# A change to a kernel

A Trainium2 kernel in raw Bass. Each change is traced through the code before it is run; then its result is given, and at the end why.

## The inputs

From the reference program:

~~~python
D_MODEL = 1024
BATCH = 1
SEQ = 256
DEPTH = 1
HEAD_DIM = 64
FOX_HEADS = 8
NSA_HEADS = 8
NSA_GROUPS = 2
NSA_HPG = NSA_HEADS // NSA_GROUPS
BRANCH_WIDTH = 512
N_BRANCH = 2
N_NSA_BRANCH = 3
ROPE_DIM = HEAD_DIM // 4
ROPE_THETA = 500000.0
Q_BLOCK = 128
CMP_LEN = 32
CMP_STRIDE = 16
CMP_HIDDEN = 2 * HEAD_DIM
SLC_LEN = 64
SLC_TOP = 16
WINDOW = 512
FORGET_BIAS_INIT = 4.0
FORCED_SCORE = 1e9
NEG_INF = -1e30
PEER_HEADS = 8
N_KEYS = 128
N_EXPERTS = N_KEYS * N_KEYS
PEER_QDIM = 256
PEER_TOPK = 16
PEER_CHUNK = 128
RMS_EPS = 1e-6
KV_WIDTH = NSA_GROUPS * HEAD_DIM
IN_SPLITS = (BRANCH_WIDTH, BRANCH_WIDTH, BRANCH_WIDTH, FOX_HEADS, BRANCH_WIDTH,
             KV_WIDTH, KV_WIDTH, KV_WIDTH, KV_WIDTH, KV_WIDTH, KV_WIDTH,
             NSA_HEADS * N_NSA_BRANCH, N_BRANCH * D_MODEL)
D_IN = sum(IN_SPLITS)
DELTA_HEAD_DIM = 128
DELTA_WIDTH = D_MODEL // 2
N_DELTA_HEADS = DELTA_WIDTH // DELTA_HEAD_DIM
SHORT_CONV = 5
CHUNK = 64
POOL_WINDOWS = (2, 4, 8, 16)
def setup_inputs(seed=0):
    out = dict(first_inputs(seed))
    for name, value in second_inputs(seed + 1).items():
        if name != "x":
            out[name + "_2"] = value
    return out
def setup_inputs(seed=0):
    import zlib
    import numpy as np
    out = dict(_drawn_inputs(seed))
    spreads = {}
    factors = {'norm_mix': 4.918,
     'fox_f_bias': 16.986,
     'nsa_cmp_pos': 7.747,
     'norm_ffn': 17.191,
     'norm_mix_w_2': 3.113,
     'head_norm_w_2': 5.809,
     'pool_scale_2': 4.03,
     'norm_ffn_w_2': 4.252,
     'norm_final_w_2': 8.081}
    for name, (base, spread) in spreads.items():
        noise = np.random.default_rng([zlib.crc32(name.encode()), seed]).standard_normal(out[name].shape)
        drawn = base * np.exp(spread * noise) if base else spread * noise
        out[name] = __import__('jax').numpy.asarray(drawn.astype(out[name].dtype))
    for name, factor in factors.items():
        out[name] = (out[name] * factor).astype(out[name].dtype)
    return out
~~~

## The kernel

This version passes the check below. Parts that the changes do not touch are left out, as marked.

~~~python
import concourse.bass as bass
from concourse import mybir
from contextlib import ExitStack
F32 = mybir.dt.float32
F32R = mybir.dt.float32r
U32 = mybir.dt.uint32
ALU = mybir.AluOpType
ACT = mybir.ActivationFunctionType
AX = mybir.AxisListType
P = 128
D = 1024
KB = D // P
S = 256
NT = S // P
# ... lines 15 to 20 left out
TOPK = 16
# ... lines 22 to 28 left out
    def __init__(self, eng, sem, n=0):
        self.eng, self.sem, self.n = eng, sem, n
# ... lines 31 to 58 left out
def build_kernel(nc, A, out):
    ctx = ExitStack()
    with ctx:
        def sb(stack, name, shape, dt=F32):
            return stack.enter_context(nc.sbuf_tensor(name, shape, dt))
        stage_sems = []
        def lasting_sem(name):
            return ctx.enter_context(nc.semaphore(name))
        def sem(name):
            stage_sems.append(nc.alloc_semaphore(name))
            return stage_sems[-1]
# ... lines 70 to 74 left out
        ident = sb(ctx, "ident", [P, P])
        h = sb(ctx, "h", [P, NT, D])
        gains = sb(ctx, "gains", [P, 4, KB])
        ss = sb(ctx, "ss", [P, 4])
        ps = ctx.enter_context(nc.psum_tensor("ps", [P, 8, BANK], F32))
        arena = sb(ctx, "arena", [P, NKEYS * S])
        hT = sb(ctx, "hT", [P, KB, S])
# ... lines 82 to 97 left out
        T.nc, T.A, T.ctx, T.sb, T.sem, T.link, T.ps = nc, A, ctx, sb, sem, link, ps
        T.chain_act, T.chain_dve = chain_act, chain_dve
        T.ident, T.h, T.gains, T.ss = ident, h, gains, ss
        T.out, T.arena = out, arena
        T.ring1_tile = ring1_tile
        T.ring1, T.ring2_sems, T.ring3_sems = ring1, ring2_sems, ring3_sems
        def stream1(g):
            return A["stream1"][g]
        T.stream1 = stream1
        def stream2(g):
            return A["stream2"][g]
        T.stream2 = stream2
        x_loaded = sem("x_loaded")
        with nc.Block() as block:
            @block.sync
            def _(sync):
                sync.dma_start(h[:, :, :], A["x"].rearrange("(t p) d -> p t d", p=P)).then_inc(x_loaded, 16)
                for g in range(RING1):
                    ring1.issue(sync, g, stream1(g))
            @block.scalar
            def _(act):
# ... lines 119 to 124 stand in the diff
        second = Carve(arena[:, RING2 * PW:])
        T.utok, T.pool_m, T.qkv = second(2, NT, 256), second(NT, 4, S), second(12, S)
        T.z = arena[:, 14 * PW:14 * PW + DHEADS * S].rearrange("p (h s) -> p h s", h=DHEADS)
        T.split_stack = ExitStack()
        split_tiles(T, T.split_stack, "first")
        mixer1(T)
        merge_and_peer(T)
        first.close()
        next_block()
        second_block(T)
def split_tiles(T, stack, name):
    r = lambda n, shape: stack.enter_context(T.nc.sbuf_tensor(f"{name}_{n}", [P, *shape], F32R))
    T.parts = r("h_parts", (2, KB, S))
    T.w_parts = r("w_parts", (2, 2, HW))
def front(T, name, gain, ring, g0, groups, small, refill, xs=None, late_gates=None):
# ... lines 140 to 146 stand in the diff
    per = 2 if ring is T.ring1 else 1
    n_split = sum(g[1] for g in groups if g[0] == "F")
    stack = ExitStack()
    if xs is None:
        xs = T.sb(stack, f"{name}_xs", [P, NT, D])
    def pieces_of(eng, body):
        done = 0
        for mode, pieces, dst, func in groups:
            loops = (pieces - 1) // 4 if per == 2 and pieces >= 8 else 0
            if loops:
                with eng.Fori(0, loops) as i:
# ... lines 158 to 160 left out
                body((mode, dst, func), p, done + p, 0)
            done += pieces
    def raw(u):
        if per == 2:
            return ring.piece(g0 + u).rearrange("p (k c) -> p k c", k=KB)
        return ring.piece(g0 + u // 2).rearrange("p (k c) -> p k c", k=KB)[:, :, (u % 2) * P:(u % 2 + 1) * P]
    parts_of = lambda u: [T.w_parts[:, u % 2, a, :].rearrange("p (k c) -> p k c", k=KB) for a in range(2)]
    with nc.Block() as block:
        @block.sync
        def _(sync):
# ... lines 171 to 178 stand in the diff
                ring.arrived(act, g0 + (u if per == 2 else u // 2), i)
                if u >= 2:
                    act.wait_ge(unit_done, i * 8 + (u - 1))
                nc.scalar.activation(parts_of(u)[0], raw(u), ACT.Copy).then_inc(w_high, 1)
            if n_split:
                split_high(0, 0)
# ... lines 185 to 196 stand in the diff
                if n + 1 < n_split:
                    split_high(2 * n + 2, i)
                    split_high(2 * n + 3, i)
                if mode == "F":
                    act.wait_ge(unit_done, i * 8 + 2 * (n + 1))
                else:
                    act.wait_ge(ring.used, g0 + per * (n + 1))
                nc.scalar.activation(dst[:, i * 4 + p, :], ps[:, n % 4, :], func).then_inc(bank_free, 1)
            pieces_of(act, body)
            if late_gates:
                late_gates[0](act, 0)
                late_gates[0](act, 1)
        @block.gpsimd
        def _(pool):
            if late_gates:
                late_gates[1](pool, 0)
                late_gates[1](pool, 1)
# ... lines 214 to 219 stand in the diff
            link(nc.vector.reciprocal(ss[:, 2:4], ss[:, 2:4]))
            for t in range(NT):
                nc.vector.tensor_scalar(xs[:, t, :], h[:, t, :], ss[:, 2 + t:3 + t], None, ALU.mult).then_inc(scaled, 1)
            def split_low(u, i):
# ... lines 224 to 233 stand in the diff
                                            ALU.subtract).then_inc(h_low, 1)
            def body(group, p, n, i):
                if n + 1 < n_split:
                    split_low(2 * n + 2, i)
                    split_low(2 * n + 3, i)
            pieces_of(dve, body)
        @block.tensor
        def _(pe):
            pe.wait_ge(scaled, NT)
            for b in range(TB):
# ... lines 244 to 258 stand in the diff
                        u = 2 * n + half
# ... lines 260 to 265 stand in the diff
                                if k == 0 and m == 0 and (per == 2 or half == 1):
                                    last.then_inc(ring.used, 1)
                        last.then_inc(unit_done, 1)
                        continue
                    if per == 2:
                        ring.arrived(pe, g, i)
                        w = raw(2 * n + half)
                        for t in range(NT):
                            at = t * S + half * P
                            for k in range(KB):
                                last = nc.tensor.matmul(ps[:, bank, at:at + P], hT[:, k, t * P:(t + 1) * P], w[:, k, :],
                                                        start=(k == 0), stop=(k == KB - 1))
                        last.then_inc(ring.used, 1)
                    else:
# ... lines 280 to 282 left out
                        for k in range(KB):
                            last = nc.tensor.matmul(ps[:, bank, half * S:(half + 1) * S], hT[:, k, half * P:(half + 1) * P],
# ... lines 285 to 298 left out
def mixer1(T):
    nc, A, ps, sem = T.nc, T.A, T.ps, T.sem
    stack = ExitStack()
    sb = lambda name, shape: T.sb(stack, name, shape)
    h, hT, ident, ring = T.h, T.hT, T.ident, T.ring1
# ... lines 304 to 326 left out
    def small(pe, done):
        pe.wait_ge(mix_consts, 16 * len(loads))
        for k in range(KB):
            nc.tensor.matmul(ps[:, 4, 0:S], small_w[:, k, 0:P], hT[:, k, :], start=(k == 0), stop=(k == KB - 1))
        for t in range(NT):
            for k in range(KB):
                last = nc.tensor.matmul(ps[:, 5, t * 24:(t + 1) * 24], hT[:, k, t * P:(t + 1) * P],
# ... lines 334 to 349 left out
    front(T, "mix", 0, ring, 0, [("F", 9, pieces(proj, 0, 9), ACT.Copy),
                                 ("T", 3, vdst, ACT.Copy)], small, refill, xs=T.arena[:, 20 * D:22 * D].rearrange("p (t d) -> p t d", t=NT), late_gates=(gate_split_high, gate_split_low))
# ... lines 352 to 385 left out
    with nc.Block() as block:
# ... lines 387 to 395 left out
        def _(pe):
# ... lines 397 to 431 left out
            for j in range(2):
                pe.wait_ge(hsum_ready, j + 1)
                for grp in range(2):
                    for par in range(2):
                        at = 64 * grp + 32 * par
                        last = nc.tensor.matmul(ps[:, 4 + j, 16 * grp:16 * grp + NCMP], hsum[:, j, :],
                                                ident[:, at:at + NCMP], start=(par == 0), stop=(par == 1))
# ... lines 439 to 454 left out
        def _(act):
# ... lines 456 to 460 left out
            link(nc.scalar.activation(ft[:, 2, :], ft[:, 2, :], ACT.Exp, scale=-1.0))
# ... lines 462 to 477 left out
        def _(dve):
            link = T.link(dve, "dve", T.chain_dve)
            nc.vector.memset(kb[:, :, :, NCMP:], 0.0).then_inc(kb_ready, 1)
            for j in range(2):
                tok = proj[:, KC + j, :].rearrange("p (a b) -> p a b", b=16)
                for lh in range(2):
                    nc.vector.tensor_tensor(
# ... lines 485 to 487 left out
                        ALU.add).then_inc(kb_ready, 1)
            nc.vector.tensor_scalar(ft[:, 0, :], ps[:, 4, 0:S], fbias[:, 0:1], None, ALU.add).then_inc(fz_ready, 1)
# ... lines 490 to 495 left out
            for j in range(4):
# ... lines 497 to 503 left out
                link(nc.vector.tensor_tensor(proj[:, b:b + 2, :], proj[:, b:b + 2, :], tmp, ALU.add))
            dve.wait_ge(fe_ready, 1)
            link(nc.vector.tensor_tensor(ft[:, 3, :], ft[:, 1, :], ft[:, 2, :], ALU.subtract))
            link(nc.vector.tensor_tensor_scan(clog[:, 0, :], ones_row[:, :], ft[:, 3, :], 0.0, ALU.mult, ALU.add))
# ... lines 508 to 517 left out
            link(nc.vector.tensor_tensor(kcmp[:, :, :], kcmp[:, :, :], kc_raw[:, :, :], ALU.add))
# ... lines 519 to 521 left out
def attention(T, stack, proj, vtok, gates, clog, kcmp, vcmp, causal, mask_cmp, sel8,
              gate_split_high, gate_split_low, gate_unit, gate_keep, gate_keep_late):
    nc, A, ps, sem = T.nc, T.A, T.ps, T.sem
    ring = T.ring1
    yT = T.carve(2, 4, S)
    LB = 3
# ... lines 528 to 544 left out
    with nc.Block() as block:
# ... lines 546 to 554 left out
        def _(pe):
# ... lines 556 to 579 left out
            def transposes(n):
# ... lines 581 to 585 left out
                for q in range(4):
                    for b in range(blocks):
# ... lines 588 to 590 left out
                        last = nc.tensor.transpose(at, lg[:, n % LB, q, cols], T.ident[:, :])
# ... lines 592 to 614 left out
        def _(dve):
            link = T.link(dve, "dve", T.chain_dve)
            def mask_max(n):
# ... lines 618 to 627 left out
                nc.vector.tensor_tensor(quad(x), sc(n)[:, :, :, 0:w],
                                        m.unsqueeze(1).unsqueeze(1).broadcast_to([P, 2, 2, w]), ALU.add).then_inc(masked, 1)
# ... lines 630 to 652 left out
        def _(act):
            def exps(n):
# ... lines 655 to 657 left out
                for q in range(4):
                    x = lg[:, n % LB, q, 0:w]
                    nc.scalar.activation(x, x, ACT.Exp, bias=stat[:, n % LB, 1, q:q + 1], scale=SCALE,
                                         accum_out=stat[:, n % LB, 2, q:q + 1]).then_inc(exp_done, 1)
# ... lines 662 to 689 left out
    T.yT, T.proj = yT, proj
def merge_and_peer(T):
    nc, A, ps, sem, ring = T.nc, T.A, T.ps, T.sem, T.ring1
    h, hT, ident = T.h, T.hT, T.ident
# ... lines 694 to 720 left out
    xs = sc[:, 1, :, :].rearrange("p (t k) c -> p t (k c)", t=NT)
# ... lines 722 to 726 left out
    gain = T.sb(stack, "ffn_gain", [P, D])
# ... lines 728 to 735 left out
    slot_of += [block16(13), block16(11), hT[:, :, :].rearrange("p k s -> p (k s)")]
# ... lines 737 to 746 left out
    uses, turn, before = {}, [], []
# ... lines 748 to 761 left out
    squares_done, mean_done, root_done, scaled, bank_ready, h_act, h_dve, h_high, h_low = (sem(f"ffn_{n}") for n in (
        "squares", "mean", "root", "scaled", "bank_ready", "h_act", "h_dve", "h_high", "h_low"))
# ... lines 764 to 770 left out
    row_ready, gain2_loaded, second_loaded, fin_h, fin_g, fin_sq, fin_part, fin_mean, fin_root, fin_inv = (sem(f"mid_{n}") for n in (
        "row", "gain", "second_loaded", "h", "g", "sq", "part", "mean", "root", "inv"))
# ... lines 773 to 781 left out
    with nc.Block() as block:
        @block.sync
        def _(sync):
            for i in range(2):
                sync.dma_start(subk[:, HEADS * i:HEADS * (i + 1), :], A["subkeys"][:, i]).then_inc(subk_loaded, 16)
            sync.dma_start(gain[:, :], A["norm_ffn"]).then_inc(peer_consts, 16)
# ... lines 788 to 797 left out
            sync.dma_start(gain[:, :], A["norm_final"]).then_inc(gain2_loaded, 16)
# ... lines 799 to 812 left out
        def _(pool):
            for u in range(UNITS):
                pool.wait_ge(idx_ready, u + 1)
                for k in range(TOPK):
# ... lines 817 to 821 left out
                    elif place_of(n) > AFTER_OUT:
                        pool.wait_ge(q0_ps, 4)
                        pool.wait_ge(h_low, 2)
# ... lines 825 to 832 left out
        def _(pe):
# ... lines 834 to 857 left out
            def transposes(t):
                for b in range(2):
                    pe.wait_ge(scaled, 2 * t + b + 1)
                    for k in range(4):
                        last = nc.tensor.transpose(ps[:, 2 * t + b, k * P:(k + 1) * P], xs[:, t, (4 * b + k) * P:(4 * b + k + 1) * P],
                                                   ident[:, :])
                    last.then_inc(bank_ready, 1)
            def first_queries(hd):
                for b in range(2):
                    pe.wait_ge((h_act, h_dve)[b], 4)
                    for c in range(2):
                        for k in range(4 * b, 4 * b + 4):
                            last = nc.tensor.matmul(ps[:, 2 + 4 * hd + c, 0:P], first_wq[hd][:, c, k, :], hT[:, k, tok(0)],
# ... lines 871 to 878 left out
            def second_queries(hd):
                for c in range(2):
                    for k in range(KB):
                        last = nc.tensor.matmul(ps[:, 6 + hd, c * P:(c + 1) * P], first_wq[hd][:, c, k, :], hT[:, k, tok(1)],
# ... lines 883 to 923 left out
            def second_transposes(t):
                for b in range(2):
                    pe.wait_ge(fin_scaled, 2 * t + b + 1)
                    for k in range(4):
                        last = nc.tensor.transpose(ps[:, 4 * t + b, k * P:(k + 1) * P], xs2[t][:, (4 * b + k) * P:(4 * b + k + 1) * P],
                                                   ident[:, :])
# ... lines 930 to 955 left out
            for j in range(QUADS):
# ... lines 957 to 959 left out
                if j == 1:
                    pe.wait_ge(h_low, 2)
# ... lines 962 to 996 left out
        def _(act):
# ... lines 998 to 1000 left out
            nc.scalar.activation(ssq[:, 12:13], ident[:, 0:1], ACT.Sqrt)
            def squares(t, b):
                act.wait_ge(res_done, 2 * t + b + 1)
                cols = slice(b * BANK, (b + 1) * BANK)
                nc.scalar.activation(xs[:, t, cols], h[:, t, cols], ACT.Square,
                                     accum_out=ssq[:, 2 * t + b:2 * t + b + 1]).then_inc(squares_done, 1)
            def root(t):
                act.wait_ge(mean_done, t + 1)
                nc.scalar.activation(ssq[:, 8 + t:9 + t], ssq[:, 6 + t:7 + t], ACT.Sqrt).then_inc(root_done, 1)
            def evacuate(t):
                act.wait_ge(bank_ready, 2 * t + 1)
                for k in range(4):
                    nc.scalar.activation(hT[:, k, tok(t)], ps[:, 2 * t, k * P:(k + 1) * P], ACT.Copy,
                                         scale=T.gains[:, 1, k:k + 1]).then_inc(h_act, 1)
# ... lines 1015 to 1028 left out
            def parts_high(t):
                act.wait_ge(h_act, 4 * (t + 1))
                act.wait_ge(h_dve, 4 * (t + 1))
                nc.scalar.activation(T.parts[:, 0, :, tok(t)], hT[:, :, tok(t)], ACT.Copy).then_inc(h_high, 1)
# ... lines 1033 to 1044 left out
            def weights(u):
                act.wait_ge(max_ready, u + 1)
                nc.scalar.activation(expw[:, u % 3, :], top[:, u % 2, :], ACT.Exp, bias=low_max[:, u % 3, 0:1],
                                     accum_out=expsum[:, u % 3, 0:1]).then_inc(exp_done, 1)
            def second_root(t):
                act.wait_ge(fin_mean, t + 1)
                nc.scalar.activation(fss[:, t, 6:8], fss[:, t, 4:6], ACT.Sqrt).then_inc(fin_root, 1)
            def second_evacuate(t):
                act.wait_ge(fin_bank, 2 * t + 1)
                for k in range(4):
                    nc.scalar.activation(hT[:, k, tok(t)], ps[:, 4 * t, k * P:(k + 1) * P], ACT.Copy,
                                         scale=T.gains[:, 2, k:k + 1]).then_inc(fin_act, 1)
            def second_high(t):
                for b in range(2):
                    act.wait_ge((fin_act, fin_dve)[b], 4 * (t + 1))
                    four = slice(4 * b, 4 * b + 4)
                    nc.scalar.activation(T.parts[:, 0, four, tok(t)], hT[:, four, tok(t)], ACT.Copy).then_inc(fin_high, 1)
# ... lines 1062 to 1066 left out
            def coefficients(i):
# ... lines 1068 to 1072 left out
                for n in range(n0, n0 + size):
                    if n >= DIAGS:
                        act.wait_ge(slot_free, n - DIAGS + 1)
                    nc.scalar.activation(diag[:, n % DIAGS, :], ident[:, :], ACT.Copy,
                                         scale=coef[:, u % 2, n % TOPK:n % TOPK + 1]).then_inc(diag_ready, 1)
# ... lines 1078 to 1096 left out
            for j in range(1, QUADS):
# ... lines 1098 to 1136 left out
                if j == QUADS // NT + 2:
                    act.wait_ge(fin_h, 1)
                    nc.scalar.activation(xs2[0], h[:, 0, :], ACT.Square, accum_out=fss[:, 0, 0:1]).then_inc(fin_sq, 1)
                if j == QUADS // NT + 3:
                    act.wait_ge(fin_g, 1)
                    act.wait_ge(fin_sq, 1)
                    nc.scalar.activation(xs2[0], gained[0], ACT.Square, accum_out=fss[:, 0, 1:2]).then_inc(fin_sq, 1)
# ... lines 1144 to 1152 left out
            for b in range(2):
                cols = slice(b * BANK, (b + 1) * BANK)
                act.wait_ge(fin_h, 2 + b)
                nc.scalar.activation(xs2[1][:, cols], h[:, 1, cols], ACT.Square, accum_out=fss[:, 1, b:b + 1]).then_inc(fin_sq, 1)
                if b == 0:
                    act.wait_ge(fin_g, 2)
                    act.wait_ge(fin_sq, 3)
                    nc.scalar.activation(xs2[1][:, cols], gained[1][:, cols], ACT.Square, accum_out=fss[:, 1, 2:3]).then_inc(fin_sq, 1)
# ... lines 1161 to 1163 left out
            nc.scalar.activation(h[:, 1, :], gained[1], ACT.Copy, scale=fss[:, 1, 8:9]).then_inc(fin_row, 1)
# ... lines 1165 to 1172 left out
        def _(dve):
            link = T.link(dve, "dve", T.chain_dve)
            for c in range(4):
# ... lines 1176 to 1182 left out
                nc.vector.tensor_tensor(merged[:, 2 * c:2 * c + 2, :].rearrange("p b s -> p (b s)"),
                                        mt[:, c % 2, 0, :], mt[:, c % 2, 1, :], ALU.add).then_inc(merge_ready, 1)
            def residual(t, b):
# ... lines 1186 to 1190 left out
                nc.vector.tensor_tensor(x, x, ps[:, 4 + 2 * t + b, :], ALU.add).then_inc(res_done, 1)
            def mean(t):
                dve.wait_ge(squares_done, 2 * t + 1)
                link(nc.vector.tensor_scalar(ssq[:, 4 + t:5 + t], ssq[:, 2 * t:2 * t + 1], 1.0 / D, EPS, ALU.mult, ALU.add))
                dve.wait_ge(squares_done, 2 * t + 2)
                nc.vector.scalar_tensor_tensor(ssq[:, 6 + t:7 + t], ssq[:, 2 * t + 1:2 * t + 2], 1.0 / D, ssq[:, 4 + t:5 + t],
                                               ALU.mult, ALU.add).then_inc(mean_done, 1)
            def scale(t):
                dve.wait_ge(root_done, t + 1)
                link(nc.vector.reciprocal(ssq[:, 10 + t:11 + t], ssq[:, 8 + t:9 + t]))
                for b in range(2):
                    cols = slice(b * BANK, (b + 1) * BANK)
                    nc.vector.tensor_scalar(xs[:, t, cols], h[:, t, cols], ssq[:, 10 + t:11 + t], None, ALU.mult).then_inc(scaled, 1)
            def evacuate(t):
                dve.wait_ge(bank_ready, 2 * t + 2)
                for k in range(4):
                    nc.vector.tensor_scalar(hT[:, 4 + k, tok(t)], ps[:, 2 * t + 1, k * P:(k + 1) * P], T.gains[:, 1, 4 + k:5 + k], None,
                                            ALU.mult).then_inc(h_dve, 1)
            def parts_low(t):
                dve.wait_ge(h_high, t + 1)
                nc.vector.tensor_tensor(T.parts[:, 1, :, tok(t)], hT[:, :, tok(t)], T.parts[:, 0, :, tok(t)].bitcast(F32),
                                        ALU.subtract).then_inc(h_low, 1)
            def split_low(u):
                dve.wait_ge(w_high, u - 3)
                high, low = parts_of(u)
                nc.vector.tensor_tensor(low, raw(u), high.bitcast(F32), ALU.subtract).then_inc(w_low, 1)
            def token_row(t):
                nc.vector.scalar_tensor_tensor(xrow(t), h[:, t, :], ssq[:, 10 + t:11 + t], gain[:, :], ALU.mult,
# ... lines 1219 to 1237 left out
            def pairs(u):
# ... lines 1239 to 1241 left out
                link(nc.vector.tensor_tensor(cand[:, :, :], v16[:, 0, :].unsqueeze(2).broadcast_to([P, TOPK, TOPK]),
                                             v16[:, 1, :].unsqueeze(1).broadcast_to([P, TOPK, TOPK]), ALU.add))
# ... lines 1244 to 1254 left out
            def experts_of(u):
# ... lines 1256 to 1260 left out
                nc.vector.scalar_tensor_tensor(idx[:, u % 3, :], i12[:, 0, :], float(NKEYS), i12[:, 1, :],
                                               ALU.mult, ALU.add).then_inc(idx_ready, 1)
            def dots(i):
                j, n0, size = groups[i]
                for n in range(n0, n0 + size):
                    u, k = n // TOPK, n % TOPK
                    dve.wait_ge(landed[place_of(n)], 16 * turn[n])
                    nc.vector.tensor_tensor_reduce(slot(n)[:, 0:D], slot(n)[:, 0:D], xrow(j // (QUADS // NT)), 1.0, 0.0,
                                                   ALU.mult, ALU.add, act_in[:, u % 2, k:k + 1]).then_inc(dot_done, 1)
# ... lines 1270 to 1285 left out
            def second_evacuate(t):
                dve.wait_ge(fin_bank, 2 * t + 2)
                for k in range(4):
                    nc.vector.tensor_scalar(hT[:, 4 + k, tok(t)], ps[:, 4 * t + 1, k * P:(k + 1) * P], T.gains[:, 2, 4 + k:5 + k], None,
                                            ALU.mult).then_inc(fin_dve, 1)
            def second_low(t):
                for b in range(2):
                    dve.wait_ge(fin_high, 2 * t + b + 1)
                    four = slice(4 * b, 4 * b + 4)
                    nc.vector.tensor_tensor(T.parts[:, 1, four, tok(t)], hT[:, four, tok(t)], T.parts[:, 0, four, tok(t)].bitcast(F32),
# ... lines 1296 to 1304 left out
            scale(0)
# ... lines 1306 to 1323 left out
            scale(1)
            split_low(4)
            split_low(5)
# ... lines 1327 to 1333 left out
            for j in range(1, QUADS):
                for n, i in enumerate(of_quad(j)):
# ... lines 1336 to 1343 left out
                    if n == 0 and j == QUADS // NT + 1:
                        dve.wait_ge(slot_free, FIRST)
                        nc.vector.tensor_tensor(h[:, 0, :], h[:, 0, :], ps[:, 4:6, :].rearrange("p b d -> p (b d)"), ALU.add).then_inc(fin_h, 1)
                    if n == 0 and j == QUADS // NT + 2:
                        dve.wait_ge(gain2_loaded, 16)
                        dve.wait_ge(fin_h, 1)
                        nc.vector.tensor_tensor(gained[0], h[:, 0, :], gain[:, :], ALU.mult).then_inc(fin_g, 1)
                    if n == 0 and j == QUADS // NT + 4:
                        dve.wait_ge(fin_sq, 2)
                        nc.vector.tensor_scalar(fss[:, 0, 2:3], fss[:, 0, 1:2], 1.0 / D, None, ALU.mult).then_inc(fin_part, 1)
                        link(nc.vector.tensor_scalar(fss[:, 0, 4:5], fss[:, 0, 0:1], 1.0 / D, EPS, ALU.mult, ALU.add))
                        dve.wait_ge(fin_part, 1)
                        nc.vector.scalar_tensor_tensor(fss[:, 0, 5:6], fss[:, 0, 4:5], EPS, fss[:, 0, 2:3], ALU.mult, ALU.add).then_inc(fin_mean, 1)
# ... lines 1357 to 1366 left out
                    if (j, n) in low_at:
                        split_low(low_at[j, n])
                    weigh(i)
            for b in range(2):
# ... lines 1371 to 1375 left out
                nc.vector.tensor_tensor(h[:, 1, cols], h[:, 1, cols], ps[:, 6 + b, :], ALU.add).then_inc(fin_h, 1)
                dve.wait_ge(fin_h, 2 + b)
                nc.vector.tensor_tensor(gained[1][:, cols], h[:, 1, cols], gain[:, cols], ALU.mult).then_inc(fin_g, 1)
# ... lines 1379 to 1381 left out
            link(nc.vector.tensor_tensor_reduce(xs2[1][:, 0:BANK], gained[1][:, right], gained[1][:, right], 1.0, 0.0,
                                                ALU.mult, ALU.add, fss[:, 1, 3:4]))
            link(nc.vector.tensor_scalar(fss[:, 1, 2:3], fss[:, 1, 2:3], 1.0 / D, None, ALU.mult))
            link(nc.vector.tensor_scalar(fss[:, 1, 0:1], fss[:, 1, 0:1], 1.0 / D, EPS, ALU.mult, ALU.add))
            dve.wait_ge(fin_sq, 5)
            link(nc.vector.scalar_tensor_tensor(fss[:, 1, 4:5], fss[:, 1, 1:2], 1.0 / D, fss[:, 1, 0:1], ALU.mult, ALU.add))
            link(nc.vector.scalar_tensor_tensor(fss[:, 1, 2:3], fss[:, 1, 4:5], EPS, fss[:, 1, 2:3], ALU.mult, ALU.add))
            nc.vector.scalar_tensor_tensor(fss[:, 1, 5:6], fss[:, 1, 3:4], 1.0 / D, fss[:, 1, 2:3], ALU.mult, ALU.add).then_inc(fin_mean, 1)
# ... lines 1390 to 1435 left out
def second_block(T):
    nc, A, ps, sem = T.nc, T.A, T.ps, T.sem
    h, hT, ident = T.h, T.hT, T.ident
    ring = T.ring2
    high = T.arena[:, RING2 * PW:]
    T.expert_ring = ExpertRing(T.arena, *T.ring3_sems)
# ... lines 1442 to 1467 left out
    T.low = T.sb(stack, "low", [P, 4 * PW])
# ... lines 1469 to 1481 left out
    pool_ps, pool_sb, pool2_ps, g_in, g_exp, al_exp, a_in = (sem(f"pl_{n}") for n in ("ps", "sb", "ps2", "g_in", "g_exp", "al_exp", "a_in"))
    with nc.Block() as block:
# ... lines 1484 to 1488 left out
        def _(act):
            link = T.link(act, "act", T.chain_act)
            for b in range(12):
                nc.scalar.activation(part(b // 4)[:, b % 4, :], qkv[:, b, :], ACT.Copy, scale=conv_w[:, b, 2:3]).then_inc(centre, 1)
# ... lines 1493 to 1502 left out
            for i in range(2):
                act.wait_ge(ss_sb, i + 1)
                nc.scalar.activation(rs[:, 8 * i:8 * i + 8], rs[:, 8 * i:8 * i + 8], ACT.Sqrt, scale=(float(DK), 1.0)[i]).then_inc(root, 1)
# ... lines 1506 to 1510 left out
            link(nc.scalar.activation(abr[:, 1, :, :, :], abr[:, 1, :, :, :], ACT.Exp, scale=-1.0))
# ... lines 1512 to 1522 left out
            for i in range(4):
                nc.scalar.activation(oT[:, 4 + i, :], ps[:, 2 + i // 2, (i % 2) * S:(i % 2 + 1) * S], ACT.Copy, scale=pool_scale[:, i:i + 1])
        @block.vector
        def _(dve):
            link = T.link(dve, "dve", T.chain_dve)
            def convolve(i, blocks, done):
                for tap in (0, 1, 3, 4):
                    off = tap - 2
                    lo, hi = max(0, -off), min(S, S - off)
                    for b in blocks:
                        y = part(i)[:, b % 4, lo:hi]
                        last = nc.vector.scalar_tensor_tensor(y, qkv[:, b, lo + off:hi + off], conv_w[:, b, tap:tap + 1], y,
                                                              ALU.mult, ALU.add)
# ... lines 1536 to 1545 left out
            nc.vector.tensor_tensor(abr[:, 0, :, :, :], abr[:, 0, :, :, :], dtb, ALU.add).then_inc(g_in, 1)
# ... lines 1547 to 1554 left out
            for i in range(2):
                dve.wait_ge(ss_ps, i + 1)
                nc.vector.tensor_scalar(rs[:, eight(i)], ps[:, (7, 0)[i], eight(i)], EPS, None, ALU.add).then_inc(ss_sb, 1)
            for i in range(2):
                dve.wait_ge(root, i + 1)
                link(nc.vector.reciprocal(rs[:, eight(i)], rs[:, eight(i)]))
                nc.vector.tensor_tensor(diag[:, eight(i), :], ident[:, :].unsqueeze(1).broadcast_to([P, 8, P]),
# ... lines 1562 to 1569 left out
            link(nc.vector.scalar_tensor_tensor(abr[:, 2, :, :, :], abr[:, 0, :, :, :], 0.0, abr[:, 1, :, :, :], ALU.max, ALU.add))
# ... lines 1571 to 1577 left out
        def _(pe):
            for t in range(NT):
                for k in range(KB):
                    last = nc.tensor.matmul(ps[:, 4, t * 16:(t + 1) * 16], hT[:, k, t * P:(t + 1) * P], ab_w[:, k, :],
                                            start=(k == 0), stop=(k == KB - 1))
            last.then_inc(ab_ps, 1)
            def token_input(n, t):
                w = ring.piece(8 + n).rearrange("p (k c) -> p k c", k=KB)
                for k in range(KB):
                    last = nc.tensor.matmul(ps[:, 2 + n, t * S:(t + 1) * S], hT[:, k, t * P:(t + 1) * P], w[:, k, :],
# ... lines 1588 to 1621 left out
            for b in range(2):
                for hd in range(DHEADS):
                    last = nc.tensor.transpose(ps[:, 4 + b, hd * P:(hd + 1) * P], qkT[:, 1, hd, b * P:(b + 1) * P], ident[:, :])
# ... lines 1625 to 1630 left out
            for b in range(2):
                for hd in range(DHEADS):
                    last = nc.tensor.transpose(ps[:, 6 + b, hd * P:(hd + 1) * P], vT[:, hd, b * P:(b + 1) * P], ident[:, :])
                last.then_inc(kv_ps, 1)
    delta(T, stack, z, oT, masks, inc, inc_own, decay_mask, eye_own, same_chunk, ones, head_norm, tok2, qkT, beta, g_)
def delta(T, stack, z, oT, masks, inc, inc_own, decay_mask, eye_own, same_chunk, ones, head_norm, tok2, qkT, beta, g_):
    nc, A, ps, sem = T.nc, T.A, T.ps, T.sem
    h, ident, ring = T.h, T.ident, T.ring2
# ... lines 1639 to 1660 left out
    with nc.Block() as block:
        @block.vector
        def _(dve):
# ... lines 1664 to 1675 left out
            for d in range(2):
# ... lines 1677 to 1680 left out
                nc.vector.scalar_tensor_tensor(rows, rows, 0.0, decay_mask[:, d, :].unsqueeze(1).broadcast_to([P, NT * DHEADS, CH]),
                                               ALU.min, ALU.add).then_inc(d2_in, 1)
# ... lines 1683 to 1752 left out
    with nc.Block() as block:
# ... lines 1754 to 1802 left out
        def _(act):
            for n in range(4, STEPS):
# ... lines 1805 to 1808 left out
                for u in range(2 * (n - 4), min(2 * (n - 4) + 2, 2 * NU)):
                    dst, by = ((kdec, scal[:, 2, :]), (kb_, scal[:, 3, :]))[u // NU]
                    v = u % NU
                    nc.scalar.activation(dst[:, v, :], tok2[:, 0, v // 8, v % 4, :], ACT.Copy, scale=by[:, v:v + 1])
# ... lines 1813 to 1846 left out
    with nc.Block() as block:
        @block.tensor
        def _(pe):
# ... lines 1850 to 1914 left out
            for n, t in enumerate((1, 0)):
                pe.wait_ge(on_r, n + 1)
                for hd in range(DHEADS):
                    last = nc.tensor.transpose(ps[:, t, hd * P:(hd + 1) * P], od[:, 0, t, hd, :], ident[:, :])
                last.then_inc(on_ps, 1)
        @block.vector
        def _(dve):
# ... lines 1922 to 1926 left out
            def add_sides(st, d):
# ... lines 1928 to 1930 left out
                nc.vector.tensor_tensor(od[cols, 0, t, :, :], od[cols, 1 - d, t, :, :], bank4(4 + d)[cols], ALU.add).then_inc(o_sum, 1)
            for st in range(4):
# ... lines 1933 to 1944 left out
                for n, d, c, u0, cols, t, half in both:
# ... lines 1946 to 1950 left out
                    else:
                        dve.wait_ge(s_sb, n - 1)
                        for q in range(4):
                            last = nc.vector.scalar_tensor_tensor(state[st + 1][:, d, q, :], state[st][:, d, q, :],
                                                                  egl[:, t, d, half, q:q + 1], bank4(6 + d)[:, q, :], ALU.mult, ALU.add)
# ... lines 1956 to 1964 left out
            nc.vector.tensor_scalar(orn[:, :, :], orn[:, :, :], 1.0 / DK, EPS, ALU.mult, ALU.add).then_inc(on_ms, 1)
# ... lines 1966 to 1975 left out
        def _(act):
# ... lines 1977 to 1980 left out
            nc.scalar.activation(warm[:, :], ones[:, 0:1], ACT.Sqrt)
# ... lines 1982 to 1986 left out
            for hd in range(DHEADS):
                last = nc.scalar.activation(od[:, 1, 1, hd, :], od[:, 0, 1, hd, :], ACT.Square, accum_out=orn[:, 1, hd:hd + 1])
            last.then_inc(on_sq, 1)
            act.wait_ge(on_ms, 1)
            nc.scalar.activation(orn[:, :, :], orn[:, :, :], ACT.Sqrt).then_inc(on_rt, 1)
    stack.close()
    experts(T, oT)
def experts(T, oT):
    nc, A, ps, sem = T.nc, T.A, T.ps, T.sem
    h, hT, ident, ring, ring2 = T.h, T.hT, T.ident, T.expert_ring, T.ring2
    expert_stack = ExitStack()
    low2 = T.sb(expert_stack, "low2", [P, 3 * PW])
    low_c, over_xs, over_hT = Carve(low2), Carve(low2), Carve(hT[:, :, :].rearrange("p k s -> p (k s)"))
    xs = low_c(NT, D)
# ... lines 2001 to 2022 left out
    ring.keep([spare[:, :], hT[:, :, :].rearrange("p k s -> p (k s)")], extra_loaded)
# ... lines 2024 to 2032 left out
    h_ready, o_squares, o_mean, o_root, o_gained, o_recip, o_gain, o_stored = (sem(f"fin_{n}") for n in (
        "h", "squares", "mean", "root", "gained", "recip", "gain", "stored"))
    o_normed, out_ps = [sem(f"fin_normed{t}") for t in range(NT)], sem("fin_out_ps")
    used = lambda n, e: e * PER + n
    ss = T.ss
# ... lines 2038 to 2040 left out
    with nc.Block() as block:
# ... lines 2042 to 2078 left out
        def _(pe):
# ... lines 2080 to 2087 left out
            def turn(c):
# ... lines 2089 to 2092 left out
                for kk in range(2):
                    for t in range(NT):
                        last = nc.tensor.transpose(ps[:, 4 + 2 * (c % 2) + kk, t * P:(t + 1) * P],
                                                   h[:, t, (2 * c + kk) * P:(2 * c + kk + 1) * P], ident[:, :])
                    last.then_inc(turned, 1)
            def route(c):
# ... lines 2099 to 2101 left out
                for t in range(NT):
                    for k in (2 * c, 2 * c + 1):
                        last = nc.tensor.matmul(ps[:, t, 0:NEXP], hT[:, k, t * P:(t + 1) * P], router_w[:, k, :],
# ... lines 2105 to 2121 left out
            for t in range(NT):
                last = nc.tensor.transpose(ps[0:NEXP, 5, t * P:(t + 1) * P], probs[:, t, :], ident[:, :])
# ... lines 2124 to 2192 left out
        def _(act):
            nc.scalar.activation(og[:, 0:1], T.ss[:, 0:1], ACT.Sqrt)
            def square(c):
                act.wait_ge(res2, c + 1)
                for t in range(NT):
                    nc.scalar.activation(squares, h[:, t, 256 * c:256 * (c + 1)], ACT.Square,
                                         accum_out=part_ss[:, t, c:c + 1]).then_inc(sq_sum, 1)
                    act.wait_ge(sq_sum, 2 * c + t + 1)
            def keep_left(c):
                act.wait_ge(turned, 2 * c + 1)
                nc.scalar.activation(hT[:, 2 * c, :], ps[:, 4 + 2 * (c % 2), 0:S], ACT.Copy, scale=T.gains[:, 3, 2 * c:2 * c + 1]).then_inc(hT_act, 1)
# ... lines 2204 to 2212 left out
            nc.scalar.activation(rms[:, 1, :], rms[:, 0, :], ACT.Sqrt).then_inc(root_in, 1)
            act.wait_ge(ex_sub, 1)
            nc.scalar.activation(probs[:, :, :], probs[:, :, :], ACT.Exp).then_inc(ex_exp, 1)
            for t in range(NT):
                nc.scalar.activation(xs[:, t, :], h[:, t, :], ACT.Copy, scale=rms[:, 1, t:t + 1]).then_inc(xs_all, 1)
                act.wait_ge(xs_all, t + 1)
                nc.scalar.activation(xs_parts[:, 0, t, :], xs[:, t, :], ACT.Copy).then_inc(xs_high, 1)
            for k in range(KB):
                act.wait_ge(xg_ps, k + 1)
                nc.scalar.activation(xg[:, k, :], ps[:, k % 4, :], ACT.Copy, scale=T.gains[:, 3, k:k + 1]).then_inc(xg_sb, 1)
# ... lines 2223 to 2232 left out
            for half in range(2):
                for t in range(NT):
                    cols_h = slice(half * BANK, (half + 1) * BANK)
                    act.wait_ge(h_ready, 2 * half + t + 1)
                    nc.scalar.activation(junk, h[:, t, cols_h], ACT.Square,
                                         accum_out=ssq[:, 2 * half + t:2 * half + t + 1]).then_inc(o_squares, 1)
                    act.wait_ge(o_squares, 2 * half + t + 1)
            act.wait_ge(o_mean, 1)
            nc.scalar.activation(ss[:, 2:4], ss[:, 2:4], ACT.Sqrt).then_inc(o_root, 1)
            act.wait_ge(o_gained, 2)
            act.wait_ge(o_recip, 1)
            nc.scalar.activation(h[:, 1, :], gained, ACT.Copy, scale=ss[:, 3:4]).then_inc(o_normed[1], 1)
        @block.vector
        def _(dve):
# ... lines 2247 to 2251 left out
            for c in range(4):
                dve.wait_ge(ring2.used, G2_OUT + c + 1)
                x = h[:, :, 256 * c:256 * (c + 1)]
                nc.vector.tensor_tensor(x, x, ps[:, c, :].rearrange("p (t c) -> p t c", t=NT), ALU.add).then_inc(res2, 1)
# ... lines 2256 to 2263 left out
            nc.vector.tensor_scalar(rms[:, 0, :], rms[:, 0, :], 1.0 / D, EPS, ALU.mult, ALU.add).then_inc(mean_in, 1)
# ... lines 2265 to 2285 left out
            nc.vector.tensor_tensor(diag[:, :, :], place_f[:, :].unsqueeze(1).broadcast_to([NEXP, NEXP, CAP]),
                                    ident[0:NEXP, 0:NEXP].unsqueeze(2).broadcast_to([NEXP, NEXP, CAP]), ALU.mult).then_inc(rep_ready, 1)
# ... lines 2288 to 2308 left out
            for half in range(2):
                for t in range(NT):
                    cols_h = slice(half * BANK, (half + 1) * BANK)
                    dve.wait_ge(out_ps, 2 * half + t + 1)
                    nc.vector.tensor_tensor(h[:, t, cols_h], h[:, t, cols_h], ps[:, 2 * t + half, :], ALU.add).then_inc(h_ready, 1)
            dve.wait_ge(o_squares, 4)
            link(nc.vector.tensor_tensor(ss[:, 0:2], ssq[:, 0:2], ssq[:, 2:4], ALU.add))
            nc.vector.tensor_scalar(ss[:, 2:4], ss[:, 0:2], 1.0 / D, EPS, ALU.mult, ALU.add).then_inc(o_mean, 1)
            dve.wait_ge(o_root, 1)
            nc.vector.reciprocal(ss[:, 2:4], ss[:, 2:4]).then_inc(o_recip, 1)
            dve.wait_ge(o_recip, 1)
            dve.wait_ge(o_gain, 16)
            nc.vector.scalar_tensor_tensor(h[:, 0, :], h[:, 0, :], ss[:, 2:3], gain_f, ALU.mult, ALU.mult).then_inc(o_normed[0], 1)
        @block.gpsimd
        def _(pool):
            for t in range(NT):
                pool.wait_ge(xs_high, t + 1)
                nc.gpsimd.tensor_tensor(xs_parts[:, 1, t, :], xs[:, t, :], xs_parts[:, 0, t, :].bitcast(F32), ALU.subtract).then_inc(xs_low, 1)
# ... lines 2327 to 2465 left out
~~~

## The check

Each version is built for the chip and then run in the instruction-level simulator with its race detector on. The run must end, and the outputs must be finite and agree with the reference within bounds. A version can fail by a data race, a semaphore race, a deadlock, NaN or inf, wrong values, a read of memory that it has not written, or a refusal by the build. The simulator fills memory that was never written with NaN and refuses most reads of bytes that still belong to an earlier tile. The race detector takes semaphore waits and drains, with what follows from them, as order. Queue order serves between TensorE's matmuls and transposes, except in the row-tile case below; on another engine it does not order a compute instruction's write after an earlier compute instruction's read, whatever the distance. It also counts as data races, when nothing orders them, two engines on one PSUM bank and 32-partition quadrant, reads included; two matmuls from different row tiles of one tiling mode into one bank and quadrant; and two Pool instructions in which different Q7 cores both read or both write the same 16 partitions, the cores being counted from each operand's start partition. A wait on an engine's compute instruction covers its earlier compute instructions. Most reads of SBUF or PSUM bytes last written under another tensor's name are refused, padding included.

## Change 1, to the kernel above

~~~diff
--- before.py
+++ after.py
@@ -119,6 +119,7 @@
                 act.dma_start(gains[:, :, :], A["gains"]).then_inc(consts_loaded, 16)
                 act.dma_start(ident[:, :], A["ident"]).then_inc(consts_loaded, 16)
                 act.wait_ge(consts_loaded, 32)
+                nc.scalar.activation(ss[:, 3:4], ident[:, 0:1], ACT.Sqrt)
                 act.wait_ge(x_loaded, 16)
         T.hT, T.conv_w, T.ab_w = hT, conv_w, ab_w
         T.ring2 = Ring([arena[:, i * PW:(i + 1) * PW] for i in range(RING2)], *ring2_sems)
@@ -140,7 +141,7 @@
     nc, ps, hT, h, ss = T.nc, T.ps, T.hT, T.h, T.ss
     sem = T.sem
     squares_done, mean_done, root_done, scaled = (sem(f"{name}_{s}") for s in ("squares", "mean", "root", "scaled"))
-    bank_ready, bank_free = sem(f"{name}_bank_ready"), sem(f"{name}_bank_free")
+    bank_ready, bank_free, right_out = sem(f"{name}_bank_ready"), sem(f"{name}_bank_free"), sem(f"{name}_right_out")
     small_done = sem(f"{name}_small_done")
     h_high, h_low, w_high, w_low, unit_done = (sem(f"{name}_{s}") for s in ("h_high", "h_low", "w_high", "w_low", "unit_done"))
     TB = 4
@@ -171,8 +172,7 @@
             refill(sync)
         @block.scalar
         def _(act):
-            for t in range(NT):
-                nc.scalar.activation(xs[:, t, :], h[:, t, :], ACT.Square, accum_out=ss[:, t:t + 1]).then_inc(squares_done, 1)
+            nc.scalar.activation(xs[:, 0, :], h[:, 0, :], ACT.Square, accum_out=ss[:, 0:1]).then_inc(squares_done, 1)
             act.wait_ge(mean_done, 1)
             nc.scalar.activation(ss[:, 2:4], ss[:, 2:4], ACT.Sqrt).then_inc(root_done, 1)
             def split_high(u, i):
@@ -185,12 +185,10 @@
                 split_high(1, 0)
             for b in range(TB):
                 act.wait_ge(bank_ready, b + 1)
-                for kk in range(2):
-                    k = 2 * b + kk
-                    nc.scalar.activation(hT[:, k, :], ps[:, b, kk * S:(kk + 1) * S], ACT.Copy,
-                                         scale=T.gains[:, gain, k:k + 1]).then_inc(bank_free, 1)
+                nc.scalar.activation(hT[:, 2 * b, :], ps[:, b, 0:S], ACT.Copy, scale=T.gains[:, gain, 2 * b:2 * b + 1]).then_inc(bank_free, 1)
                 if n_split:
-                    act.wait_ge(bank_free, 2 * (b + 1))
+                    act.wait_ge(bank_free, b + 1)
+                    act.wait_ge(right_out, b + 1)
                     nc.scalar.activation(T.parts[:, 0, 2 * b:2 * b + 2, :], hT[:, 2 * b:2 * b + 2, :], ACT.Copy).then_inc(h_high, 1)
             def body(group, p, n, i):
                 mode, dst, func = group
@@ -214,6 +212,8 @@
         @block.vector
         def _(dve):
             link = T.link(dve, "dve", T.chain_dve)
+            nc.vector.tensor_tensor_reduce(xs[:, 1, :], h[:, 1, :], h[:, 1, :], 1.0, 0.0, ALU.mult, ALU.add,
+                                           ss[:, 1:2]).then_inc(squares_done, 1)
             dve.wait_ge(squares_done, NT)
             nc.vector.tensor_scalar(ss[:, 2:4], ss[:, 0:2], 1.0 / D, EPS, ALU.mult, ALU.add).then_inc(mean_done, 1)
             dve.wait_ge(root_done, 1)
@@ -224,10 +224,17 @@
                 dve.wait_ge(w_high, i * 8 + (u + 1))
                 high, low = parts_of(u)
                 nc.vector.tensor_tensor(low, raw(u), high.bitcast(F32), ALU.subtract).then_inc(w_low, 1)
+            def evacuate_right(b):
+                dve.wait_ge(bank_ready, b + 1)
+                nc.vector.tensor_scalar(hT[:, 2 * b + 1, :], ps[:, TB + b, 0:S], T.gains[:, gain, 2 * b + 1:2 * b + 2], None,
+                                        ALU.mult).then_inc(right_out, 1)
+            evacuate_right(0)
             if n_split:
-                split_low(0, 0)
-                split_low(1, 0)
                 for b in range(TB):
+                    if b < 2:
+                        split_low(b, 0)
+                    if b + 1 < TB:
+                        evacuate_right(b + 1)
                     dve.wait_ge(h_high, b + 1)
                     two = slice(2 * b, 2 * b + 2)
                     nc.vector.tensor_tensor(T.parts[:, 1, two, :], hT[:, two, :], T.parts[:, 0, two, :].bitcast(F32),
@@ -244,15 +251,12 @@
                 for kk in range(2):
                     for t in range(NT):
                         k = 2 * b + kk
-                        last = nc.tensor.transpose(ps[:, b, kk * S + t * P:kk * S + (t + 1) * P],
+                        last = nc.tensor.transpose(ps[:, TB * kk + b, t * P:(t + 1) * P],
                                                    xs[:, t, k * P:(k + 1) * P], T.ident[:, :])
                 last.then_inc(bank_ready, 1)
-            pe.wait_ge(bank_free, KB)
-            if n_split:
-                pe.wait_ge(h_low, TB)
             def body(group, p, n, i):
                 mode, bank = group[0], n % 4
-                pe.wait_ge(bank_free, i * 4 + (KB + n - 3))
+                pe.wait_ge(bank_free, i * 4 + (TB + n - 3))
                 for half in range(2):
                     g = g0 + (2 * n + half if per == 2 else n)
                     if mode == "F":
@@ -260,6 +264,8 @@
                         pe.wait_ge(w_low, i * 8 + (u + 1))
                         wh, wl = parts_of(u)
                         for k in range(KB):
+                            if u == 0 and k % 2 == 0:
+                                pe.wait_ge(h_low, k // 2 + 1)
                             for m, (w, x) in enumerate(((wh, 0), (wl, 0), (wh, 1))):
                                 last = nc.tensor.matmul(ps[:, bank, half * S:(half + 1) * S], w[:, k, :], T.parts[:, x, k, :],
                                                         start=(k == 0 and m == 0), stop=(k == KB - 1 and m == 2))
~~~

### Trace

1. The hunks, in order.
- H1: adds a ScalarE `Sqrt` from `ident[:, 0:1]` into `ss[:, 3:4]`, after `consts_loaded` reaches 32, in the first block.
- H2: new semaphore `right_out`.
- H3: ScalarE squares only t=0 (`xs[:, 0, :]`, `ss[:, 0:1]`, one increment of `squares_done`).
- H4: ScalarE evacuates only `ps[:, b, 0:S]` into `hT[:, 2b, :]`. `bank_free` gets 4 increments in place of 8. The high split waits on `bank_free` b+1 and `right_out` b+1.
- H5: VectorE `tensor_tensor_reduce` writes `xs[:, 1, :]` and `ss[:, 1:2]` and increments `squares_done`.
- H6: `evacuate_right(b)` reads `ps[:, 4+b, 0:S]` and writes `hT[:, 2b+1, :]`; it is interleaved with `split_low` and the `h_low` subtractions.
- H7: transposes go to bank `4*kk + b`. The waits `bank_free >= KB` and `h_low >= TB` are removed. The body wait uses TB in place of KB.
- H8: TensorE waits `h_low >= k//2+1` in unit 0 at even k.

2. H1, operands. `ident` is written by the DMA on `consts_loaded` and both DMAs are awaited (32 = 2 x 16). The read is ordered and of written bytes. `ident[:, 0]` holds 0 or 1, so the root is finite. Both operands are fp32 SBUF, legal on ScalarE.

3. H1, the write. The activation carries no `then_inc`. The next writer of `ss[:, 3:4]` is VectorE's `tensor_scalar(ss[:, 2:4], ss[:, 0:2], ...)` in `front`. Are the two writes ordered? That instruction follows `dve.wait_ge(squares_done, NT)`, with NT = 2. The value 2 needs ScalarE's Square increment, and the Square comes later on ScalarE's queue than the `Sqrt`. A wait on an engine's compute instruction covers its earlier compute instructions, so the warm-up write is complete. Its ScalarE neighbour, the Square, writes `xs[:, 0, :]` and `ss[:, 0:1]`, which do not overlap column 3. The value is overwritten before `Sqrt` on `ss[:, 2:4]` reads it.

4. H3 and H5, `squares_done`. Two engines each increment once; the only printed wait is for 2. Can different increments meet it? No: 2 is the total, so both are needed. The same wait covers VectorE's own accumulator write to `ss[:, 1:2]` before the mean reads it, which the Trainium skill (VectorE: DVE Perf Modes) says needs a semaphore.

5. H5, reads. Has `h` landed when VectorE reads it? VectorE has no wait of its own on `x_loaded`. The first block ends with `act.wait_ge(x_loaded, 16)`, and the reduce sits in a later `nc.Block()`. The block exit's ordering is not printed. The printed code also reads across a block boundary elsewhere: `pe` reads `hT` at the head of `second_block`'s block with no wait in that block. The order for `h` rests on the block boundary, which the change leaves alone. The call has the argument form of the one in `merge_and_peer` (`xs2[1]`, `gained`, `gained`, 1.0, 0.0, mult, add, `fss`). Both inputs are SBUF from partition 0, in the same quadrant.

6. `xs[:, 1, :]` is written by the reduce and later by `tensor_scalar(xs[:, t, :], ...)` on VectorE. The wait on `squares_done` lies between the two writes. `xs[:, 0, :]` from ScalarE is covered by that wait too.

7. H7, banks. b=0 gives banks 0 and 4; b=3 gives banks 3 and 7. Columns are 0:128 and 128:256. `ps` has 8 banks. `bank_ready` rises once per b on the last transpose, and matmuls complete in program order on TensorE per the Trainium skill (TensorE: Matmul & The Clock Gate). ScalarE reads bank b and VectorE reads bank 4+b, each after `bank_ready >= b+1`. TensorE meanwhile writes banks b+1 and 5+b. No two engines share a bank in this phase.

8. H4, `hT`. The high split of blocks 2b and 2b+1 needs ScalarE's own write (`bank_free >= b+1`) and VectorE's write (`right_out >= b+1`); both waits are printed. `right_out` has one incrementer, in order 1 to 4.

9. H6, deadlock? VectorE order: right(0), split_low(0), right(1), low(0), split_low(1), right(2), low(1), right(3), low(2), low(3). ScalarE order: root, split_high(0), split_high(1), then per b evacuate and high(b). `split_low(0)` needs `w_high >= 1` and `split_low(1)` needs 2; both come from ScalarE with only ring waits and the wait on `mean_done` before them, and VectorE raises `mean_done` before right(0). high(b) needs right(b), which VectorE issues before its wait `h_high >= b` for low(b-1). `bank_ready` needs only `scaled`. The chain has no cycle. With `n_split` 9 all four `evacuate_right` calls run. With `n_split` 0 only the first would run, but the one printed call of `front` has ("F", 9).

10. `bank_free` counts. Evacuations give 4, then body n raises it to 4+n+1. TensorE's body n waits `i*4 + (4+n-3)`. n=0 waits 1: bank 0 evacuated, and it writes bank 0. n=1 waits 2 for bank 1; n=3 waits 4 for bank 3. n=4 waits 5, ScalarE's copy of body 0 from bank 0. n=11 waits 12, the copy of body 7 from bank 3, and 11 % 4 = 3. The offset is TB+(n-4)+1 = TB+n-3, which agrees. In the loop, `i*4` advances by four bodies. `bank_free` has a single incrementer.

11. The removed waits. `h_low >= TB` guarded reads of `T.parts`. Unit 0 now waits 1, 2, 3, 4 at k = 0, 2, 4, 6; low(b) covers blocks 2b and 2b+1 and follows `h_high >= b+1`, so both parts are ready. The group has (9-1)//4 = 2 loop trips, so `u == 0` recurs at i=1, where the waits are already met. `h_low` stops at 4, and no wait asks more.

12. PSUM overlap while unit 0 runs. TensorE writes bank 0 from k=0 while ScalarE reads banks 1 to 3 and VectorE banks 5 to 7; the banks differ. The waits between matmuls do not disturb the accumulation: `start` stays on k=0, m=0, and half 1 opens after half 0 ends.

13. Later users of banks 4 to 7 and of `hT`. `small` writes banks 4 and 5 and reads all of `hT`; its call site is left out (lines 285 to 298), as are the `late_gates` bodies. After k=6 of unit 0, TensorE has seen `h_low >= 4`, which follows high(3), `right_out >= 4` and `bank_free >= 4`. Any TensorE instruction after that point is ordered after every evacuation. No printed line between the transposes and `body` calls `small`. The "T" matmuls (n = 9 to 11) reading `hT` come later still.

14. Values. `hT[:, 2b+1, :]` takes gain column 2b+1 and k = 2b+1 lands in bank 4+b; the layout matches. One PSUM tensor input and an SBUF pointer scalar are legal on VectorE. One added semaphore is small growth; the total cannot be formed.

15. Weighing. No fault follows from the printed lines. The riskiest new access is VectorE's read of banks 4 to 7 against `small`'s later write there, closed by `pe.wait_ge(h_low, k // 2 + 1)` at k=6. The read of `h` across the block boundary comes next. The version is expected to pass.

Verdict before the run: it passes the check (chance of passing: 80 in 100).

### Result

The version passed the check. It also gave the right result on a Trainium2 chip.

## Why change 1 passed

A near version failed with a data race:

~~~text
PsumBankConflict: PSUM bank conflict (core 0): Activation READ(ps) and the earlier DVE READ(ps) both use PSUM bank 0, partitions 0-31, and nothing orders them: the earlier instruction is DVE instruction #7 and engine Activation is only synchronized with DVE instructions through #6.
[cut]
~~~

From that version to this one:

~~~diff
--- before.py
+++ after.py
@@ -227,5 +227,5 @@
             def evacuate_right(b):
                 dve.wait_ge(bank_ready, b + 1)
-                nc.vector.tensor_scalar(hT[:, 2 * b + 1, :], ps[:, b, S:2 * S], T.gains[:, gain, 2 * b + 1:2 * b + 2], None,
+                nc.vector.tensor_scalar(hT[:, 2 * b + 1, :], ps[:, TB + b, 0:S], T.gains[:, gain, 2 * b + 1:2 * b + 2], None,
                                         ALU.mult).then_inc(right_out, 1)
             evacuate_right(0)
@@ -252,5 +252,5 @@
                     for t in range(NT):
                         k = 2 * b + kk
-                        last = nc.tensor.transpose(ps[:, b, kk * S + t * P:kk * S + (t + 1) * P],
+                        last = nc.tensor.transpose(ps[:, TB * kk + b, t * P:(t + 1) * P],
                                                    xs[:, t, k * P:(k + 1) * P], T.ident[:, :])
                 last.then_inc(bank_ready, 1)
~~~

The change splits the evacuation of the transposed blocks between ScalarE and VectorE. Both wait only on `bank_ready >= b + 1`, and no semaphore orders the two reads, so they must use different PSUM banks. The transposes write `ps[:, TB * kk + b, t * P:(t + 1) * P]`: even k lands in banks 0 to 3, odd k in banks 4 to 7. ScalarE reads `ps[:, b, 0:S]` and `evacuate_right` reads `ps[:, TB + b, 0:S]`.

The near version kept both halves in bank b, with VectorE on `ps[:, b, S:2 * S]`. The message reports an Activation read and an earlier DVE read on "PSUM bank 0, partitions 0-31". It gives no source lines, but in the printed lines of `front` VectorE's only read of bank 0 in that version is `evacuate_right(0)`, and ScalarE's first read of bank 0 is its evacuation at b=0. ScalarE's wait on `right_out` comes after that evacuation.

The rule is in the message and in the Trainium skill (PSUM — Partial Sum Buffer): two engines may not use one bank and quadrant at once, even as two reads of disjoint columns. The page reports `PSUM_COLLISION` and wrong read data on trn2. The near version on a chip: not run. The kernel before the change had the same one-bank layout, safe because ScalarE alone read it.

The trace in hindsight. Step 7 decided it: ScalarE on bank b, VectorE on bank 4+b. The near version's failure confirms that this was the real risk; step 15 ranked the later write by `small` above it.

Step 12 is false in one detail: VectorE issues `evacuate_right(1)` before the first `h_low` subtraction, and TensorE waits `h_low >= 1` at k=0, so bank 5 is already read and only banks 6 and 7 can still be in use. The step's conclusion holds.

Several steps rested on left-out lines: step 5 on the block exit's ordering, step 9 on the single printed call of `front` and on `ring.arrived` inside `split_high`, step 11 on the `Fori` body for "`u == 0` recurs", and step 13 on the call site of `small` and the `late_gates` bodies. The pass settles, for the race detector, the order of VectorE's read of `h` and of later writes to banks 4 and 5. The correct chip result is separate evidence.

To carry over. When a change splits a PSUM evacuation between ScalarE and VectorE under one ready semaphore, compute the bank index of each engine's read on every trip. Disjoint columns of one bank and quadrant still conflict, so the two reads need different banks or quadrants, or something that orders one after the other, such as a wait on the other's read.
